# Rescheduling across engines: earlier cache-page loads, gating-weight splits moved to the Pool engine, later down-projection splits, and output transposes grouped by half

A Trainium2 kernel in raw Bass, reviewed for correctness before it was run.

## The reference

~~~python
import math
import functools
import jax
import jax.numpy as jnp
from jax import lax
import numpy as np
D_MODEL = 1024
BATCH = 1
SEQ = 512
DEPTH = 1
DEC_BATCH = 8
DEC_SEQ = 8
PAST_LEN = 2048
PAGE_SIZE = 128
N_HEADS = 8
HEAD_DIM = 128
HD_ATT = N_HEADS * HEAD_DIM
ATT_SCALE = HEAD_DIM ** -0.5
N_IDX_HEADS = 8
IDX_DIM = 64
IDX_SCALE = IDX_DIM ** -0.5 * N_IDX_HEADS ** -0.5
TOPK_MAX = 256
Q_BLOCK = 32
N_BUCKETS = 32
MAX_DISTANCE = 128
CHUNK = 128
SG_GROUPS = 8
SG_GROUP_DIM = 128
D_SG = SG_GROUPS * SG_GROUP_DIM
D_FF = 2816
CONV_W = 3
EPS = 1e-6
IN_SPLIT_SIZES = (HD_ATT, HD_ATT, HD_ATT, N_IDX_HEADS * IDX_DIM, N_IDX_HEADS, IDX_DIM, D_SG, D_SG, D_MODEL, D_MODEL)
W_IN_COLS = sum(IN_SPLIT_SIZES)
kernel_name = 'hybrid_dsa_gmlp_convffn_step'
def rmsnorm(x, g):
    xf = x.astype(jnp.float32)
    y = xf * lax.rsqrt(jnp.mean(xf * xf, axis=-1, keepdims=True) + EPS)
    return (y * g.astype(jnp.float32)).astype(x.dtype)
def rel_bucket(dist):
    n = jnp.maximum(dist, 0)
    max_exact = N_BUCKETS // 2
    nf = jnp.maximum(n, max_exact).astype(jnp.float32)
    large = max_exact + (jnp.log(nf / max_exact) / math.log(MAX_DISTANCE / max_exact)
                         * (N_BUCKETS - max_exact)).astype(jnp.int32)
    return jnp.where(n < max_exact, n, jnp.minimum(large, N_BUCKETS - 1))
def project(xn, w_in):
    B, T, _ = xn.shape
    h = xn @ w_in
    offs = np.cumsum(IN_SPLIT_SIZES)[:-1].tolist()
    q, k, v, iq, iw, ik, su, sv, ga, gb = jnp.split(h, offs, axis=-1)
    return (q.reshape(B, T, N_HEADS, HEAD_DIM), k.reshape(B, T, N_HEADS, HEAD_DIM),
            v.reshape(B, T, N_HEADS, HEAD_DIM), iq.reshape(B, T, N_IDX_HEADS, IDX_DIM),
            iw, ik, su, sv, ga, gb)
def dsa_select(iq, iw, ik, q_pos, topk):
    rel = jax.nn.relu(jnp.einsum('bthd,bsd->bths', iq, ik).astype(jnp.float32))
    score = jnp.einsum('bths,bth->bts', rel, iw.astype(jnp.float32)) * IDX_SCALE
    key_pos = jnp.arange(ik.shape[1], dtype=jnp.int32)
    score = jnp.where(key_pos[None, None, :] <= q_pos[None, :, None], score, -jnp.inf)
    _, idx = lax.top_k(score, topk)
    valid = idx <= q_pos[None, :, None]
    return idx, valid
def dsa_attend(q, k_sel, v_sel, idx, valid, q_pos, rel_bias):
    B, T = q.shape[:2]
    logits = jnp.einsum('bthd,btkhd->bthk', q, k_sel).astype(jnp.float32) * ATT_SCALE
    bias = rel_bias[rel_bucket(q_pos[None, :, None] - idx)]
    logits = logits + jnp.swapaxes(bias, -1, -2).astype(jnp.float32)
    logits = jnp.where(valid[:, :, None, :], logits, -jnp.inf)
    p = jax.nn.softmax(logits, axis=-1).astype(v_sel.dtype)
    out = jnp.einsum('bthk,btkhd->bthd', p, v_sel)
    return out.reshape(B, T, HD_ATT)
def dsa_prompt(q, k, v, iq, iw, ik, rel_bias):
    B, S = q.shape[:2]
    topk = min(TOPK_MAX, S // 4)
    gather = jax.vmap(lambda rows, ids: rows[ids])
    def block(i):
        s0 = i * Q_BLOCK
        qb = lax.dynamic_slice_in_dim(q, s0, Q_BLOCK, axis=1)
        iqb = lax.dynamic_slice_in_dim(iq, s0, Q_BLOCK, axis=1)
        iwb = lax.dynamic_slice_in_dim(iw, s0, Q_BLOCK, axis=1)
        q_pos = s0 + jnp.arange(Q_BLOCK, dtype=jnp.int32)
        idx, valid = dsa_select(iqb, iwb, ik, q_pos, topk)
        return dsa_attend(qb, gather(k, idx), gather(v, idx), idx, valid, q_pos, rel_bias)
    out = lax.map(block, jnp.arange(S // Q_BLOCK, dtype=jnp.int32))
    return jnp.swapaxes(out, 0, 1).reshape(B, S, HD_ATT)
def dsa_sample(q, k, v, iq, iw, ik, cache_k, cache_v, cache_idx_k, page_table, rel_bias):
    DB, DS = q.shape[:2]
    past = page_table.shape[1] * PAGE_SIZE
    topk = min(TOPK_MAX, (past + DS) // 4)
    ik_past = cache_idx_k[page_table].reshape(DB, past, IDX_DIM)
    ik_all = jnp.concatenate([ik_past.astype(ik.dtype), ik], axis=1)
    q_pos = past + jnp.arange(DS, dtype=jnp.int32)
    idx, valid = dsa_select(iq, iw, ik_all, q_pos, topk)
    is_past = (idx < past)[..., None, None]
    pidx = jnp.minimum(idx, past - 1)
    phys = jax.vmap(lambda pt, ids: pt[ids])(page_table, pidx // PAGE_SIZE)
    slot = pidx % PAGE_SIZE
    nidx = jnp.clip(idx - past, 0, DS - 1)
    gather = jax.vmap(lambda rows, ids: rows[ids])
    k_sel = jnp.where(is_past, cache_k[phys, slot].astype(k.dtype), gather(k, nidx))
    v_sel = jnp.where(is_past, cache_v[phys, slot].astype(v.dtype), gather(v, nidx))
    return dsa_attend(q, k_sel, v_sel, idx, valid, q_pos, rel_bias)
def spatial_gating(su, sv, g, w_s, b):
    B, T, _ = su.shape
    u = jax.nn.gelu(su)
    v = rmsnorm(jax.nn.gelu(sv), g)
    n_chunks = -(-T // CHUNK)
    pad = n_chunks * CHUNK - T
    vc = jnp.pad(v, ((0, 0), (0, pad), (0, 0))).reshape(B, n_chunks, CHUNK, SG_GROUPS, SG_GROUP_DIM)
    causal = jnp.tril(jnp.ones((CHUNK, CHUNK), dtype=bool))
    w_causal = jnp.where(causal[None], w_s, 0).astype(vc.dtype)
    s = jnp.einsum('gts,bcsgd->bctgd', w_causal, vc) + b.T[:, :, None]
    s = s.reshape(B, n_chunks * CHUNK, D_SG)[:, :T]
    return u * s, v
def conv_ffn(xn, conv_state, w_up, conv_w, conv_b, w_down):
    T = xn.shape[1]
    h = xn @ w_up
    hp = jnp.concatenate([conv_state.astype(h.dtype), h], axis=1)
    c = conv_b
    for j in range(CONV_W):
        c = c + conv_w[j] * hp[:, j:j + T]
    gate, val = jnp.split(c, 2, axis=-1)
    return (jax.nn.silu(gate) * val) @ w_down, hp[:, T:]
def trunk_layer(x, conv_state, attend, norm_mix_g, w_in, sg_norm_g, sg_w_s, sg_b, w_branch_a, w_branch_b,
                w_out, norm_ffn_g, w_up, ffn_conv_w, ffn_conv_b, w_down):
    xn = rmsnorm(x, norm_mix_g)
    q, k, v, iq, iw, ik, su, sv, ga, gb = project(xn, w_in)
    o_a = attend(q, k, v, iq, iw, ik)
    o_b, sg_v = spatial_gating(su, sv, sg_norm_g, sg_w_s, sg_b)
    merged = jax.nn.sigmoid(ga) * (o_a @ w_branch_a) + jax.nn.sigmoid(gb) * (o_b @ w_branch_b)
    x = x + merged @ w_out
    h, new_conv = conv_ffn(rmsnorm(x, norm_ffn_g), conv_state, w_up, ffn_conv_w, ffn_conv_b, w_down)
    return x + h, (k, v, ik, new_conv, sg_v)
def setup_inputs(seed: int = 0) -> dict:
    key = jax.random.key(seed)
    ks = jax.random.split(key, 24)
    f32 = jnp.float32
    n_pages = PAST_LEN // PAGE_SIZE
    n_used = DEC_BATCH * n_pages
    n_phys = n_used + n_used // 4
    def nrm(k, shape, scale=1.0):
        return jax.random.normal(k, shape, f32) * scale
    page_table = jax.random.permutation(ks[6], n_phys)[:n_used].reshape(DEC_BATCH, n_pages).astype(jnp.int32)
    return {
        'x_prompt': nrm(ks[0], (BATCH, SEQ, D_MODEL)),
        'x_sample': nrm(ks[1], (DEC_BATCH, DEC_SEQ, D_MODEL)),
        'cache_k': nrm(ks[2], (DEPTH, n_phys, PAGE_SIZE, N_HEADS, HEAD_DIM)),
        'cache_v': nrm(ks[3], (DEPTH, n_phys, PAGE_SIZE, N_HEADS, HEAD_DIM)),
        'cache_idx_k': nrm(ks[4], (DEPTH, n_phys, PAGE_SIZE, IDX_DIM)),
        'state_ffn_conv': nrm(ks[5], (DEPTH, DEC_BATCH, CONV_W - 1, 2 * D_FF)),
        'page_table': page_table,
        'rel_bias': nrm(ks[7], (N_BUCKETS, N_HEADS), 0.5),
        'norm_mix_g': 1.0 + nrm(ks[8], (DEPTH, D_MODEL), 0.05),
        'w_in': nrm(ks[9], (DEPTH, D_MODEL, W_IN_COLS), D_MODEL ** -0.5),
        'sg_norm_g': 1.0 + nrm(ks[10], (DEPTH, D_SG), 0.05),
        'sg_w_s': nrm(ks[11], (DEPTH, SG_GROUPS, CHUNK, CHUNK), CHUNK ** -0.5),
        'sg_b': 1.0 + nrm(ks[12], (DEPTH, SG_GROUPS, CHUNK), 0.05),
        'w_branch_a': nrm(ks[13], (DEPTH, HD_ATT, D_MODEL), HD_ATT ** -0.5),
        'w_branch_b': nrm(ks[14], (DEPTH, D_SG, D_MODEL), D_SG ** -0.5),
        'w_out': nrm(ks[15], (DEPTH, D_MODEL, D_MODEL), D_MODEL ** -0.5),
        'norm_ffn_g': 1.0 + nrm(ks[16], (DEPTH, D_MODEL), 0.05),
        'w_up': nrm(ks[17], (DEPTH, D_MODEL, 2 * D_FF), D_MODEL ** -0.5),
        'ffn_conv_w': nrm(ks[18], (DEPTH, CONV_W, 2 * D_FF), CONV_W ** -0.5),
        'ffn_conv_b': nrm(ks[19], (DEPTH, 2 * D_FF), 0.01),
        'w_down': nrm(ks[20], (DEPTH, D_FF, D_MODEL), D_FF ** -0.5),
        'norm_final_g': 1.0 + nrm(ks[21], (D_MODEL,), 0.05),
    }
def reference(x_prompt, x_sample, cache_k, cache_v, cache_idx_k, state_ffn_conv, page_table, rel_bias,
              norm_mix_g, w_in, sg_norm_g, sg_w_s, sg_b, w_branch_a, w_branch_b, w_out, norm_ffn_g,
              w_up, ffn_conv_w, ffn_conv_b, w_down, norm_final_g):
    yp, ys = x_prompt, x_sample
    kp_l, vp_l, ikp_l, cp_l = [], [], [], []
    ks_l, vs_l, iks_l, cs_l, sgs_l = [], [], [], [], []
    for l in range(DEPTH):
        lw = (norm_mix_g[l], w_in[l], sg_norm_g[l], sg_w_s[l], sg_b[l], w_branch_a[l], w_branch_b[l],
              w_out[l], norm_ffn_g[l], w_up[l], ffn_conv_w[l], ffn_conv_b[l], w_down[l])
        attend_p = functools.partial(dsa_prompt, rel_bias=rel_bias)
        attend_s = functools.partial(dsa_sample, cache_k=cache_k[l], cache_v=cache_v[l],
                                     cache_idx_k=cache_idx_k[l], page_table=page_table, rel_bias=rel_bias)
        conv0 = jnp.zeros((yp.shape[0], CONV_W - 1, 2 * D_FF), yp.dtype)
        yp, (kp, vp, ikp, cp, _) = trunk_layer(yp, conv0, attend_p, *lw)
        ys, (k_s, v_s, ik_s, c_s, sg_s) = trunk_layer(ys, state_ffn_conv[l], attend_s, *lw)
        kp_l.append(kp); vp_l.append(vp); ikp_l.append(ikp); cp_l.append(cp)
        ks_l.append(k_s); vs_l.append(v_s); iks_l.append(ik_s); cs_l.append(c_s); sgs_l.append(sg_s)
    y_prompt = rmsnorm(yp, norm_final_g)
    y_sample = rmsnorm(ys, norm_final_g)
    return (y_prompt, y_sample,
            jnp.stack(kp_l), jnp.stack(vp_l), jnp.stack(ikp_l), jnp.stack(cp_l),
            jnp.stack(ks_l), jnp.stack(vs_l), jnp.stack(iks_l), jnp.stack(cs_l), jnp.stack(sgs_l))
_drawn_inputs = setup_inputs
def setup_inputs(seed=0):
    import zlib
    import numpy as np
    out = dict(_drawn_inputs(seed))
    spreads = {}
    factors = {'sg_b': 3.138, 'ffn_conv_b': 8.0}
    for name, (base, spread) in spreads.items():
        noise = np.random.default_rng([zlib.crc32(name.encode()), seed]).standard_normal(out[name].shape)
        drawn = base * np.exp(spread * noise) if base else spread * noise
        out[name] = jnp.asarray(drawn.astype(out[name].dtype))
    for name, factor in factors.items():
        out[name] = (out[name] * factor).astype(out[name].dtype)
    return out
~~~

## The kernel before

This version passed the check below.

Parts that the change does not touch are left out, as marked.

~~~python
import math
from contextlib import ExitStack
import numpy as np
import concourse.bass as bass
from concourse import mybir
F32 = mybir.dt.float32
F32R = mybir.dt.float32r
I32 = mybir.dt.int32
ALU = mybir.AluOpType
ACT = mybir.ActivationFunctionType
AX_X = mybir.AxisListType.X
P = 128
D = 1024
KT = D // P
TP = 512
NB_, NS = 8, 8
TS = NB_ * NS
T = TP + TS
HALF = T // 2
R = 5
H, HD = 8, 128
IDX = 64
PAGE, NPAGES = 128, 16
PAST = PAGE * NPAGES
NKEY = PAST + NS
NPG = NPAGES + 1
NCOL = NPG * PAGE
FF = 2816
FB = FF // P
TOPK_P, TOPK_S = 128, 256
EPS = 1e-6
ATT_SCALE = HD ** -0.5
IDX_SCALE = IDX ** -0.5 * 8 ** -0.5
NEG = -float(2 ** 120)
MARK = -3.4028234663852886e38
ARENA = 16512
BIASW = 384
COL = dict(q=0, k=1024, v=2048, iq=3072, iw=3584, ik=3592, su=3656, sv=4680, ga=5704, gb=6728)
SP_OFF = [0, 128, 384, 768]
SP_COLS = 1280
_CONST = [('ident', 128), ('newcausal', 8), ('newblock', 64), ('caus', 128), ('bd', 64), ('rep', 64),
          ('swap', 128), ('dup', 128), ('selp', 512), ('selT', 256), ('hmask', 8), ('bucket', BIASW)]
KEPT = 6
# ... lines 44 to 47 left out
NCONST = _at
NKEPT = sum(w for _, w in _CONST[:KEPT])
def shape_constants():
# ... lines 51 to 73 left out
    put('newcausal', np.where(t[None, :] <= np.tile(t, NB_)[:, None], 0.0, NEG))
# ... lines 75 to 79 left out
    put('rep', (t[:, None] == np.tile(t, NB_)[None, :]).astype(np.float32))
# ... lines 81 to 85 left out
    put('bucket', hot)
    return c
def hybrid_kernel(nc, x_prompt, x_sample, cache_k, cache_v, cache_idx_k, state_ffn_conv, page_table, rel_bias,
                  norm_mix_g, w_in, sg_norm_g, sg_w_s, sg_b, w_branch_a, w_branch_b, w_out, norm_ffn_g,
# ... lines 90 to 93 left out
    bias_scr = nc.dram_tensor("bias_scratch", (P, H, BIASW), F32, kind="Internal").ap()
    mask_scr = nc.dram_tensor("mask_scratch", (TS, NCOL), F32, kind="Internal").ap()
    sv_scr = nc.dram_tensor("sv_scratch", (R, P, D), F32, kind="Internal").ap()
    side_scr = {k: nc.dram_tensor(f"{k}_scratch", (P, KT, T), F32, kind="Internal").ap() for k in ('ga', 'gb', 'su')}
    x_scr = [nc.dram_tensor(f"x_scratch{i}", (P, KT, T), F32, kind="Internal").ap() for i in range(2)]
# ... lines 99 to 110 left out
            self.uses[at] += 1
            self.at = 1 - at
    single, pair = Singles(4), Pairs()
    side = ([('sv', c, r) for c in range(4) for r in range(R)] + [('ga', c) for c in range(8)]
            + [('gb', c) for c in range(8)] + [('su', c) for c in range(8)])
    SIDE_B = [(1, 1), (1, 1), (1, 1), (1, 1), (1, 2), (1, 2), (1, 2), (1, 2)]
    SIDE_V = [{7: 1, 16: 1}] * 3 + [{4: 1, 10: 1, 16: 1}] * 2
    side_at, todo = {}, list(side)
    def put_side(place, n):
        side_at[place] = [todo.pop(0) for _ in range(n)]
    for h in range(H):
        for i in range(2):
            put_side(('B', h, i), SIDE_B[h][i])
    put_side(('start',), 3)
    for G in range(2):
        put_side(('softmax', G, 0), 1)
        put_side(('softmax', G, 1), 0)
        for b in range(4):
            for kp, n in SIDE_V[b + G].items():
                put_side(('V', G, b, kp), n)
    assert not todo
    for r in range(R):
        for q in range(2):
            single.add('x', r, q)
    single.add('vec')
# ... lines 136 to 147 left out
    for s in range(18):
        if s < 16:
            single.add('t', s)
        if 1 <= s < 17:
            single.add('s1', s - 1)
        if s >= 2 and s % 4 == 2:
            pair.add('ss', s // 4, at=0)
        if s % 2 == 1 and s < 16:
            pair.add('q', s // 2, at=1)
    single.add('s1n')
# ... lines 158 to 220 left out
    for c in range(8):
        pair.add('dn', c)
    single.add('ho', 0)
    single.add('ho', 1)
    for a in range(2):
        single.add('rms', 2, a)
    for r in range(R):
        for q in range(2):
            single.add('y', r, q)
    NW, NH = 3, 2
    chunks, slot_value, chunk_list = {}, [0] * NW, []
    def add_chunk(name, loads, last_tile):
        n = len(chunk_list)
        slot_value[n % NW] += 16 * loads
        chunks[name] = (n, slot_value[n % NW])
# ... lines 236 to 239 left out
    for k in 'qk':
        for i in range(4):
            add_chunk((k, i), 1, (k, 2 * i + 1))
    for k in ('v', 'sv'):
        for i in range(4):
            add_chunk((k, i), 1, (k, i, R - 1))
# ... lines 246 to 250 left out
    DOWN = [(0, 0), (1, 0), (0, 1), (1, 1)] + [(c, kh) for c in range(2, 8) for kh in range(2)]
    for c, kh in DOWN:
        add_chunk(('dn', c, kh), 1, ('dn', c))
    ctx = ExitStack()
    with ctx:
        def at(name, off, words, dt=F32, rows=P):
            return nc.alloc_sbuf_tensor_at(name, [rows, words], dt, offset=ARENA + 4 * off)
        def blocks(a, n):
            return a.rearrange("p (n c) -> p n c", n=n)
        BLK = KT * T
        o_st, o_vt, o_ones, o_ptab, o_cst = 0, 120, 320, 448, 576
# ... lines 262 to 275 left out
        ST = at("ST", o_st, 120)
        VT = at("VT", o_vt, 200)
        ones = at("ones", o_ones, P)
        PTAB = at("PTAB", o_ptab, NB_ * NPAGES, I32, 1)
        CST = at("CST", o_cst, NCONST)
        NBr = blocks(at("NBr", o_nbr, 272)[:, :], 2)
        W = [at(f"W{i}", o_w + 2048 * i, 2048) for i in range(NW)]
        WL = [at(f"WL{i}", o_w + 2048 * i, 2048, F32R) for i in range(NW)]
        WH = [at(f"WH{i}", o_wh + 2048 * i, 2048, F32R) for i in range(NH)]
        R1 = at("R1", o_r1, 9728)
        R2 = at("R2", o_r2, 4608)
        SR = at("SR", o_sr, NCOL)
        R3 = at("R3", o_r3, 7424)
        RB = at("RB", o_rb, 2048)
        IKWT = blocks(at("IKWT", o_ikw, 360)[:, :], 5)
        IWS = blocks(at("IWS", o_ikw + 360, 40)[:, :], 5)
# ... lines 292 to 307 left out
        GAT = blocks(at("GAT", o_xl, BLK)[:, :], KT)
        GBT = blocks(at("GBT", o_xh, BLK)[:, :], KT)
# ... lines 310 to 312 left out
        SQ = [blocks(at(f"SQ{i}", o, BLK)[:, :], KT) for i, o in enumerate((o_xh, o_r1, o_x))]
        YN = SQ[2]
        xT = [xT0, xT1, xT2]
        oaT, obT, mT = oa.whole, ob.whole, mg.whole
        NG = 18
        GA = [[at(f"G{i}{s}", o, 2 * T * n, d) for i, (o, n) in enumerate(((o_r1, NG), (o_xh, FB - NG)))]
              for s, d in (("", F32), ("_hilo", F32R))]
        o_conv = o_r1 + 2 * T * NG
        CV = at("CV", o_conv, 4752)
        RSF = at("RSF", o_conv + 4752, T)
        STH = at("STH", o_tmp, 1496)
        STG = at("STG", o_tmp, 2 * T)
# ... lines 325 to 335 left out
        XL = blocks(R1[:, 0:5120], 5)
        BV = blocks(R1[:, 5120:8192], H)
        RBB = blocks(R1[0:32, 8192:9216], H)
        VR = blocks(R1[:, 9216:9472], 2)
        RBT = R1[0:32, 9472:9480]
        iqT = blocks(R2[:, 0:2304], 4)
        IKW = R2[:, 2304:2880]
        IKPAD = blocks(R2[:, 2880:3904], 2)
        MS = R3[:, 0:SP_COLS]
        IQB = blocks(R3[:, 1280:1792], 4)
        IQSW = blocks(R3[:, 1792:2048], 4)
        IKN = [R3[:, 2048 + 512 * i:2560 + 512 * i].rearrange("p (j a d) -> p j a d", j=4, a=2) for i in range(4)]
        IKT = [R3[:, 4096 + 512 * i:4608 + 512 * i] for i in range(2)]
        RL = [R3[:, 5120 + 512 * i:5632 + 512 * i] for i in range(2)]
        RL2 = [R3[:, 6144 + 512 * i:6656 + 512 * i] for i in range(2)]
        SWM = blocks(R3[:, 7168:7424], 4)
        IKNEW = blocks(ST[:, 0:32], 4)
        RLN = ST[:, 32:64]
        TMP32 = blocks(ST[:, 64:96], 4)
        IWC = ST[:, 96:100]
# ... lines 356 to 358 left out
        RS = [SR[:, 0:T], RSF[:, :], RSF[:, :]]
        S = SR[0:TS, :]
        BT = blocks(RB[:, 0:2048], H)
        qT = blocks(R2[:, :], H)
        V = blocks(R1[:, 0:4096], 4)
        kT = blocks(R1[:, 4096:8704], H)
        Vn = R1[:, 8704:9728]
        MB = R3[:, 1280:2560]
        L = [R3[:, 2560 + 1280 * i:3840 + 1280 * i] for i in range(2)]
        PT = blocks(R3[:, 5120:7168], 4)
        KO = [R3[:, 5120 + 1024 * i:6144 + 1024 * i] for i in range(2)]
        ring = [R1[:, 1024 * i:1024 * i + 1024] for i in range(8)]
        LS = blocks(R2[:, 0:2 * NCOL], 2)
        OS = [blocks(R2[:, 256 * i:256 * i + 256], 2) for i in range(2)]
        MG = SR
        QN = blocks(R1[:, 8192:8704], H)
        NBd = [R2[:, 4352:4608], at("NBd1", o_ikw, 256)[:, :]]
        PTs = R3[:, 0:2 * NCOL].rearrange("p (g k c) -> p g k c", g=2, k=NPG)
        QZ = R3[:, 4352:6400].rearrange("p (h b c) -> p h b c", h=H, b=8)
        kTn = blocks(R3[:, 6400:7424], H)
        KTb = [blocks(RB[:, 1024 * i:1024 * i + 1024], H) for i in range(2)]
        SV = blocks(R1[:, 4608:9728], 5)
        SG = R3[:, 0:1024]
        SB = blocks(R3[:, 1024:2048], 8)
        WS = blocks(R3[:, 2048:3072], 8)
        WT = blocks(R3[:, 3072:4096], 8)
        BD = blocks(R3[0:TS, 4096:4608], 8)
        TMPS = [SR[:, 576 * i:576 * i + 576] for i in range(2)]
        JUNK = SR[:, 1152:2176]
        HPb = [[CV[:, 594 * (2 * i + k):594 * (2 * i + k) + 594] for k in range(2)] for i in range(2)]
        CB = [[CV[:, 2376 + 592 * (2 * i + k):2968 + 592 * (2 * i + k)] for k in range(2)] for i in range(2)]
        SRAW = blocks(R1[:, 5760:6528], 6)
        STT_ = STH[:, 0:704]
        HCP = STH[:, 704:792]
        HCS = STH[:, 792:1496]
        CO = blocks(RB[:, 0:896], 7)
        YO = blocks(R1[:, 0:1024 * R], R)
        MX = [ST[:, 24 + 16 * i:28 + 16 * i] for i in range(2)]
        NM = [ST[:, 28 + 16 * i:32 + 16 * i] for i in range(2)]
        SU = [ST[:, 32 + 16 * i:36 + 16 * i] for i in range(2)]
        RC = [ST[:, 36 + 16 * i:40 + 16 * i] for i in range(2)]
        SS = ST[:, 60:65]
        EARLY = ST[:, 112:114]
        PS = ctx.enter_context(nc.psum_tensor("PS", [P, 8, 512], F32))
        sems = {}
        def S_(name):
            if name not in sems:
                sems[name] = ctx.enter_context(nc.semaphore(name))
# ... lines 407 to 444 left out
        def drains(*n):
            return single_drained[single.slots[n][1]] if n in single.slots else pair_drained[pair.slots[n][0]]
        def width(r):
            return P if r < 4 else TS
        def chunk_used(e, n):
            name, last_tile = chunk_list[n]
            if name[0] == 'dn' and name[2] == 0:
                e.wait_ge(S_("down_halves"), name[1] + 1)
            else:
                filled(e, *last_tile)
        def page_freed(e, seq):
            if seq < 8:
                if seq == 0:
                    e.wait_ge(S_("ring_free"), 1)
                return
            G, kind, n = (seq - 8) // 128, (seq - 8) // 64 % 2, (seq - 8) % 64
            if kind == 0:
                e.wait_ge(single_filled, single.slots['kp', G, n, 1][0] + 1)
            else:
                e.wait_ge(S_("v_pages_used"), 64 * G + n + 1)
        def next_chunk(tile):
            n = chunk_of(tile)
            return chunk_list[n + NW][0] if chunk_list[n][1] == tile else None
        def chunk_of(tile):
            return chunks[(tile[0], tile[1])][0] if tile[0] == 'sv' else chunks[(tile[0], tile[1] // 2)][0]
        def chunk_words(name):
            return {'ikw': 72 * KT, 'dn': 11 * P}.get(name[0], 256 * KT)
        POOL_SPLITS = ('k', 'v')
        low_count, counts = {}, [0, 0]
        for name, _ in chunk_list:
            on_pool = name[0] in POOL_SPLITS
            counts[on_pool] += 1
            low_count[name] = (S_("low_ready_pool" if on_pool else "low_ready"), counts[on_pool])
        def split_low(e, *name):
            n, c = chunks[name][0], chunk_words(name)
            e.wait_ge(S_("high_ready"), n + 1)
            e.tensor_tensor(WL[n % NW][:, 0:c], W[n % NW][:, 0:c], WH[n % NH][:, 0:c].bitcast(F32),
                            ALU.subtract).then_inc(low_count[name][0], 1)
        def split_after(split):
            first, seen = {}, set()
            for n, (name, tile) in enumerate(chunk_list):
                kind = name[0]
                if kind == 'dn':
                    continue
                elif kind in ('v', 'sv'):
                    t = (kind, name[1], 0)
                elif kind == 'up':
# ... lines 492 to 497 left out
            def after(*tile):
                for n in first.get(tile, ()):
                    if n + 1 < len(chunk_list):
                        split(*chunk_list[n + 1][0])
            return after
        def page_id(e, b, kp):
            return e.value_load(PTAB[0:1, b * NPAGES + kp:b * NPAGES + kp + 1], min_val=0, max_val=n_phys - 1)
        def idx_pages(e, s, a):
            kc, p = s // 4, s % 4
# ... lines 507 to 511 left out
        def _(sp):
# ... lines 513 to 550 left out
            sp.dma_start(VR[28:72, 1, :], ffn_conv_b[0].rearrange("(f c) -> f c", c=P)).then_inc(S_("vec_in"), 16)
            sp.dma_start(RBT, rel_bias).then_inc(S_("rb_in"), 16)
            sp.dma_start(PTAB[:, :], page_table.rearrange("(o b) n -> o (b n)", o=1)).then_inc(S_("table_in"), 16)
            sp.dma_start(CST[:, NKEPT:NCONST], consts[:, NKEPT:NCONST]).then_inc(S_("consts_in"), 16)
# ... lines 555 to 576 left out
            for h in range(H):
                for i in range(2):
                    side_loads('B', h, i)
            def load_page(seq):
                if seq >= 256:
                    return
# ... lines 583 to 586 left out
                sp.dma_start(ring[seq % 8], (cache_k, cache_v)[kind][0, bass.ds(v, 1)]
                             .rearrange("o p h d -> (o p) (h d)")).then_inc(page_in[seq % 8], 16)
            side_loads('start')
            sp.wait_ge(S_("sample_mask"), 1)
# ... lines 591 to 607 left out
            for i in range(2):
                sp.wait_ge(S_(f"side_stored{i}"), 16 * len(side) // 2)
            sp.dma_start(GAT, side_scr['ga']).then_inc(S_("ga_back"), 16)
            sp.dma_start(GBT, side_scr['gb']).then_inc(S_("gb_back"), 16)
# ... lines 612 to 639 left out
            for c, kh in DOWN[:2]:
                load_chunk(('dn', c, kh))
            filled(sp, 'up', FB - 1, 1)
            sp.dma_start(xT2, x_scr[1]).then_inc(S_("x_back"), 16)
            for c, kh in DOWN[2:]:
                load_chunk(('dn', c, kh))
            sp.wait_ge(S_("conv_rows"), 1)
            filled(sp, 'ho', 1)
# ... lines 648 to 661 left out
        def _(pool):
# ... lines 663 to 666 left out
                pool.wait_ge(S_("pool_step"), steps[0])
            link(pool.memset(IKPAD[64:128, 0, :], 0.0))
            link(pool.memset(IKPAD[0:64, 1, :], 0.0))
            link(pool.memset(IQB[:, :, :], 0.0))
            pool.memset(ones[:, :], 1.0).then_inc(S_("ones_set"), 1)
            pool.wait_ge(S_("ones_set"), 1)
            pool.wait_ge(S_("table_in"), 16)
            for s in range(4):
                idx_pages(pool, s, 1)
            pool.wait_ge(S_("rb_in"), 16)
            pool.tensor_copy(RBB, RBT[:, :, None].broadcast_to([32, H, P])).then_inc(S_("rbb_set"), 1)
            pool.wait_ge(S_("rbb_set"), 1)
            drained(pool, 'bias', H - 1)
            link(pool.memset(Vn[64:128, :], 0.0))
            pool.dma_start(bias_scr, BV).then_inc(S_("bias_out"), 16)
            pool.wait_ge(S_("bias_out"), 16)
            pool.dma_start(BT, bass.AP(bias_scr.tensor, 127, [[H * BIASW - 1, P], [BIASW, H], [1, 256]]))\
                .then_inc(S_("bt_in"), 16)
# ... lines 685 to 692 left out
            for a in range(2):
                rows = slice(64 * a, 64 * a + 64)
                d = IQB[rows, :, 64 * a:64 * a + 64].rearrange("p q (m e t) -> p q m e t", m=4, e=2)
                o = iqT[rows, :, TP:T].rearrange("p m (q u t) -> p q m u t", q=4, u=2)[:, :, :, a, :]
                w = IQSW[rows, :, :].rearrange("p m (q u t) -> p q m u t", q=4, u=2)[:, :, :, a, :]
                link(pool.tensor_copy(d[:, :, :, a, :], o))
                link(pool.tensor_copy(d[:, :, :, 1 - a, :], w))
            pool.memset(ST[:, 110:111], 0.0).then_inc(S_("iqb_ready"), 1)
            pool.wait_ge(S_("iw_ready"), 1)
            pool.dma_start(ik_prompt[0, 0].rearrange("(r p) d -> p r d", p=P), IKWT[:, 0:4, 0:64])\
# ... lines 703 to 708 left out
            for i in range(4):
                split_low(pool, 'k', i)
            split_low(pool, 'v', 0)
            for r in range(R):
                drained(pool, 'kt', r, 1)
# ... lines 714 to 729 left out
            bias_mask(0)
            for i in range(1, 4):
                split_low(pool, 'v', i)
            drained(pool, 'v', 3, 4)
            pool.dma_start(v_prompt[0, 0].rearrange("(r p) h d -> p r (h d)", p=P), V).then_inc(S_("v_stored"), 16)
            pool.dma_start(v_sample[0].rearrange("b s h d -> (b s) (h d)"), Vn[0:TS, :]).then_inc(S_("v_stored"), 16)
            for h in range(1, H):
                bias_mask(h)
            filled(pool, 'pv', H - 1)
            drained(pool, 'pv', H - 1)
            link(pool.memset(QZ, 0.0))
            link(pool.memset(kTn, 0.0))
            for G in range(2):
                for c in range(4):
                    b = 4 * G + c
                    pool.tensor_copy(QZ[:, :, b, 8 * c:8 * c + 8], qT[:, :, TP + 8 * b:TP + 8 * b + 8])
            link(pool.tensor_copy(kTn[:, :, 0:TS], kT[:, :, TP:T]))
            link(pool.tensor_copy(QN, qT[:, :, TP:T]))
            pool.wait_ge(S_("v_stored"), 32)
            pool.wait_ge(S_("k_stored0"), 48)
            pool.wait_ge(S_("k_stored1"), 32)
            pool.wait_ge(S_("nbr_in"), 16 * 32)
            pool.wait_ge(S_("stored_pool"), 32)
            for g in range(2):
                pool.tensor_scalar(NBd[g][:, 0:128], NBr[:, g, 0:128], NBr[:, g, 0:1], None, ALU.subtract)
                pool.tensor_scalar(NBd[g][:, 128:192].rearrange("p (b t) -> p b t", b=8),
                                   NBr[:, g, None, 128:136].broadcast_to([P, 8, 8]), NBr[:, g, 0:1], None,
                                   ALU.subtract)
                link(pool.memset(NBd[g][:, 192:256], 0.0))
            pool.memset(ST[0:1, 110:111], 0.0).then_inc(S_("ring_free"), 1)
            drained(pool, 'kl', 0, NPG - 1)
            for j in range(4):
                pool.dma_start(MG[32 * j:32 * j + 32, :], mask_scr[32:64, :]).then_inc(S_("mask_in1"), 16)
            pool.wait_ge(S_("ws_in"), 16)
            pool.affine_select(out=WS, in_=WS, pattern=[[0, 8], [-1, P]], compare_op=ALU.is_ge, fill=0.0,
                               base=0, channel_multiplier=1).then_inc(S_("ws_causal"), 1)
# ... lines 766 to 801 left out
        def _(pe):
# ... lines 803 to 866 left out
            for k in range(KT):
                rms_sum(0, k)
            pe.wait_ge(S_("rbb_set"), 1)
            pe.wait_ge(S_("consts_in"), 16)
            for h in range(H):
# ... lines 872 to 960 left out
            def prompt_logits(h):
                for r in range(4):
                    claim(pe, 'pl', h, r)
                    done(pe.matmul(bank('pl', h, r)[:, 0:P * (r + 1)], qT[:, h, P * r:P * r + P],
                                   kT[:, h, 0:P * (r + 1)], start=True, stop=True), 'pl', h, r)
            prompt_logits(0)
            for h in range(H + 1):
# ... lines 968 to 971 left out
                if h:
                    drained(pe, 'pt', h - 1, 3)
                    claim(pe, 'pv', h - 1)
                    for s in range(4):
                        last = pe.matmul(bank('pv', h - 1)[:, P * s:TP], V[:, s, HD * (h - 1):HD * h],
                                         PT[:, s, P * s:TP], start=(s == 0), stop=(s == 3), skip_group_check=True)
                    done(last, 'pv', h - 1)
                if h < H:
                    sides('B', h, 1)
                    for r in range(4):
                        pe.wait_ge(S_("probs_ready"), 4 * h + r + 1)
                        claim(pe, 'pt', h, r)
                        for s in range(r + 1):
                            last = pe.transpose(bank('pt', h, r)[:, P * s:P * s + P],
                                                L[h % 2][:, SP_OFF[r] + P * s:SP_OFF[r] + P * s + P], ident)
                        done(last, 'pt', h, r)
            sides('start')
            pe.wait_ge(S_("ring_free"), 1)
            for G in range(2):
                for n in range(65):
                    if n < 64:
                        seq = 128 * G + n
                        pe.wait_ge(page_in[seq % 8], 16 * (seq // 8 + 1))
                        for u in range(2):
                            claim(pe, 'kp', G, n, u)
                            for i in range(4):
                                h = 4 * u + i
                                last = pe.transpose(bank('kp', G, n, u)[:, P * i:P * i + P],
                                                    ring[seq % 8][:, HD * h:HD * h + HD], ident)
                            done(last, 'kp', G, n, u)
                    if n:
                        kp, bb = (n - 1) // 4, (n - 1) % 4
                        if bb == 0:
                            claim(pe, 'kl', G, kp)
                        for u in range(2):
                            drained(pe, 'kp', G, n - 1, u)
                            for j in range(4):
                                h = 4 * u + j
                                last = pe.matmul(pbank('kl', G, kp)[32 * j:32 * j + 32, u, 0:P],
                                                 QZ[:, h, 4 * G + bb, :], KTb[(n - 1) % 2][:, h, :],
                                                 start=(bb == 0), stop=(bb == 3))
                        if bb == 3:
                            done(last, 'kl', G, kp)
                claim(pe, 'kl', G, NPG - 1)
                for u in range(2):
                    for j in range(4):
                        h = 4 * u + j
                        last = pe.matmul(pbank('kl', G, NPG - 1)[32 * j:32 * j + 32, u, 0:P],
                                         QN[:, h, 32 * G:32 * G + 32], kTn[:, h, :], start=True, stop=True)
                done(last, 'kl', G, NPG - 1)
                for g in range(2):
# ... lines 1023 to 1032 left out
                for b in range(4):
                    claim(pe, 'o', G, b)
                    for kp in range(NPG):
                        if kp < NPAGES:
                            seq = 128 * G + 64 + 16 * b + kp
                            pe.wait_ge(page_in[seq % 8], 16 * (seq // 8 + 1))
                            page = ring[seq % 8]
                        else:
# ... lines 1041 to 1102 left out
            def down(c, kh):
                hi, lo = split(('dn', c, kh), P, 11)
                if kh == 0:
                    claim(pe, 'dn', c)
                for a in range(2):
                    out, t = ptile('dn', c)[:, a, :], slice(HALF * a, HALF * a + HALF)
                    for k in range(11):
                        n = 11 * kh + k
                        if c == 0 and a == 0:
                            pe.wait_ge(S_("act_ready"), n + 1)
                        pe.matmul(out, hi[:, k, :], gated(n, 0)[:, t], start=(n == 0), stop=False)
# ... lines 1114 to 1117 left out
                else:
                    done(last, 'dn', c)
            for c, kh in DOWN:
                down(c, kh)
                if (c, kh) == (1, 1):
# ... lines 1123 to 1129 left out
                            last = pe.transpose(bank('ho', q)[0:m, P * i:P * i + P], src, ident)
                        done(last, 'ho', q)
                    rms_sum(2, 0)
                elif kh == 1 and c > 1:
                    rms_sum(2, c - 1)
            rms_sum(2, 7)
            pe.wait_ge(S_("xn_whole"), 24)
            for r in range(R):
                for q in range(2):
                    claim(pe, 'y', r, q)
                    for i in range(4):
                        last = pe.transpose(bank('y', r, q)[0:width(r), P * i:P * i + P],
                                            YN[:, 4 * q + i, P * r:P * r + width(r)], ident)
                    done(last, 'y', r, q)
        @block.scalar
        def _(act):
            def split_high(*name):
                n, value = chunks[name]
                act.wait_ge(weights_in[n % NW], value)
# ... lines 1149 to 1160 left out
            def high(x, k, ready, value, signal):
                act.wait_ge(S_(ready), value)
                act.activation(x.hi_block(k), x.whole_block(k), ACT.Copy).then_inc(S_(signal), 1)
            after = split_after(split_high)
            def side_tile(*tile):
                i = side.index(tile)
# ... lines 1167 to 1179 left out
                drained(act, *tile)
                act.dma_start(out, dst if kind == 'sv' else stage[i % 2]).then_inc(S_(f"side_stored{i % 2}"), 16)
            def sides(*place):
                for tile in side_at.get(place, ()):
                    side_tile(*tile)
            def query(c):
                after('q', c)
                filled(act, 'q', c)
                act.activation(halves(qT[:, c, :]), ptile('q', c), ACT.Copy, scale=ATT_SCALE).then_inc(drains('q', c), 1)
            for r in range(R):
                filled(act, 'x', r, 0)
# ... lines 1191 to 1262 left out
            for h in range(H + 1):
                if h < H:
                    sides('B', h, 0)
                if h:
                    filled(act, 'pv', h - 1)
                    if h == 1:
                        act.wait_ge(S_("x_out"), 16)
                    act.activation(oaT[:, h - 1, 0:TP], bank('pv', h - 1), ACT.Copy).then_inc(drains('pv', h - 1), 1)
                if h < H:
                    sides('B', h, 1)
                    if h == 0:
                        act.wait_ge(S_("k_stored0"), 48)
                        act.wait_ge(S_("k_stored1"), 32)
                    for r in range(4):
                        filled(act, 'pt', h, r)
# ... lines 1278 to 1326 left out
            for k in range(KT):
                high(xn2, k, "xn_whole", 8 + k + 1, "xn_high")
            def gated_high(f):
                act.wait_ge(S_("act_whole"), f + 1)
                act.activation(gated(f, 0), gated_whole(f), ACT.Copy).then_inc(S_("act_high"), 1)
            for f in range(FB):
                for k in range(2):
# ... lines 1334 to 1339 left out
                    act.activation(hp[:, 2:2 + HALF], pt[:, 0, 0:HALF], ACT.Copy)
                    act.activation(hp[:, 2 + HALF:514], pt[:, 1, 0:TP - HALF], ACT.Copy)
                    act.activation(hp[:, 514:594].rearrange("p (b c) -> p b c", b=8)[:, :, 2:10],
                                   pt[:, 1, TP - HALF:HALF].rearrange("p (b c) -> p b c", b=8), ACT.Copy)\
                        .then_inc(drains('up', f, k), 1)
                    if k == 1 and f:
                        gated_high(f - 1)
                    drained(act, 'up', f, k)
# ... lines 1348 to 1352 left out
                act.activation(CB[f % 2][0], CB[f % 2][0], ACT.Silu).then_inc(S_("silu_done"), 1)
            split_high('dn', *DOWN[1])
            gated_high(FB - 1)
            for i in (2, 3):
                split_high('dn', *DOWN[i])
            for c in range(8):
                for i in (2 * c + 4, 2 * c + 5):
                    if i < len(DOWN):
                        split_high('dn', *DOWN[i])
                square(2, 'dn', c)
            root(2)
            for r in range(R):
                filled(act, 'y', r, 0)
                act.activation(YO[0:width(r), r, 0:512], bank('y', r, 0)[0:width(r)], ACT.Copy)\
                    .then_inc(drains('y', r, 0), 1)
        @block.vector
        def _(dve):
# ... lines 1370 to 1374 left out
            def low(x, k, ready, value, signal):
                dve.wait_ge(S_(ready), value)
                dve.tensor_tensor(x.lo_block(k), x.whole_block(k), x.hi_block(k).bitcast(F32), ALU.subtract)\
                    .then_inc(S_(signal), 1)
            after = split_after(lambda *name: split_low(dve, *name) if name[0] not in POOL_SPLITS else None)
            def squares_low():
                for k in range(4, 8):
                    dve.tensor_tensor(SQ[0][:, k, :], xT0[:, k, :], xT0[:, k, :], ALU.mult)\
                        .then_inc(S_("squares_dve"), 1)
            def normalise(i, gcol):
# ... lines 1385 to 1390 left out
                def whole(k):
                    dst = YN if i == 2 else (xn1, xn2)[i].whole
                    dve.scalar_tensor_tensor(dst[:, k, :], xT[i][:, k, :], VT[:, gcol + k:gcol + k + 1], RS[i],
                                             ALU.mult, ALU.mult).then_inc(S_("xn_whole"), 1)
                for k in range(KT):
                    whole(k)
# ... lines 1397 to 1434 left out
            dve.tensor_tensor(TMP32, blocks(bank('iwrep')[:, 0:32], 4),
                              const('hmask')[:, None, :].broadcast_to([P, 4, 8]), ALU.mult).then_inc(drains('iwrep'), 1)
            drained(dve, 'iwrep')
            link(dve.tensor_reduce(IWC, TMP32, AX_X, ALU.add))
# ... lines 1439 to 1514 left out
            dve.tensor_tensor(S[:, PAST:PAST + TS].rearrange("p (b t) -> p b t", b=8),
                              const('newblock', TS).rearrange("p (b t) -> p b t", b=8),
                              M8[:, None, :].broadcast_to([TS, 8, 8]), ALU.add).then_inc(S_("sample_mask"), 1)
            def splits(*place):
                for tile in side_at.get(place, ()):
                    after(*tile)
            splits('start')
            for G in range(2):
# ... lines 1523 to 1529 left out
                for n in range(64):
                    filled(dve, 'kp', G, n, 1)
                    dve.tensor_copy(KTb[n % 2][:, 4:8, :], blocks(bank('kp', G, n, 1), 4))\
                        .then_inc(drains('kp', G, n, 1), 1)
                    if n % 4 == 0 and n:
                        logits(n // 4 - 1)
                    if n == 48:
                        drained(dve, 'kl', G, 11)
                        dve.tensor_reduce(EARLY, LS[:, :, 0:12 * P], AX_X, ALU.max)
                logits(15)
                logits(16)
                drained(dve, 'kl', G, 16)
                for g in range(2):
                    link(dve.tensor_tensor(LS[:, g, 1920:NCOL], LS[:, g, 1920:NCOL], NBd[g], ALU.add))
                link(dve.tensor_reduce(MX[0][:, 0:2], LS[:, :, 12 * P:NCOL], AX_X, ALU.max))
                link(dve.tensor_tensor(MX[0][:, 0:2], MX[0][:, 0:2], EARLY, ALU.max))
                dve.tensor_scalar(NM[0][:, 0:2], MX[0][:, 0:2], -1.0, None, ALU.mult).then_inc(S_("sample_max"), 1)
                splits('softmax', G, 0)
# ... lines 1548 to 1596 left out
            dve.tensor_tensor(BD.rearrange("p g (b t) -> p g b t", b=8),
                              bank('bd')[0:TS, 0:64].rearrange("p (g t) -> p g t", g=8)[:, :, None, :]
                              .broadcast_to([TS, 8, 8, 8]),
                              const('bd', TS).rearrange("p (b t) -> p b t", b=8)[:, None, :, :]
                              .broadcast_to([TS, 8, 8, 8]), ALU.mult).then_inc(drains('bd'), 1)
            drained(dve, 'bd')
            dve.memset(ST[0:1, 111:112], 0.0).then_inc(S_("bd_ready"), 1)
            for g in range(8):
                filled(dve, 'sg', g)
                if g >= 2:
                    dve.wait_ge(S_("ob_whole"), g - 1)
                dve.tensor_tensor(blocks(TMPS[g % 2][:, 0:TP], 4), blocks(bank('sg', g), 4),
                                  SB[:, g, None, :].broadcast_to([P, 4, P]), ALU.add).then_inc(drains('sg', g), 1)
                filled(dve, 'sgs', g)
                dve.tensor_tensor(blocks(TMPS[g % 2][:, TP:T], 8), blocks(bank('sgs', g)[:, 0:TS], 8),
                                  SB[:, g, None, 0:8].broadcast_to([P, 8, 8]), ALU.add).then_inc(drains('sgs', g), 1)
                if g:
                    low(ob, g - 1, "ob_high", g, "ob_split")
# ... lines 1615 to 1647 left out
            for f in range(FB):
# ... lines 1649 to 1660 left out
                a, (cg, cv) = gated_whole(f), CB[f % 2]
                dve.tensor_tensor(a[:, 0:TP], cg[:, 0:TP], cv[:, 0:TP], ALU.mult)
                dve.tensor_tensor(blocks(a[:, TP:T], 8), window(cg), window(cv), ALU.mult).then_inc(S_("act_whole"), 1)
                if f:
                    gated_low(f - 1)
            split_low(dve, 'dn', *DOWN[1])
            gated_low(FB - 1)
            for i in (2, 3):
                split_low(dve, 'dn', *DOWN[i])
            for c in range(8):
                for i in (2 * c + 4, 2 * c + 5):
                    if i < len(DOWN):
                        split_low(dve, 'dn', *DOWN[i])
                residual('dn', xT2, 32, c)
                if c == 1:
                    for q in range(2):
                        filled(dve, 'ho', q)
                        if q == 0:
                            dve.tensor_copy(CO[0:88, 0, :], bank('ho', 0)[0:88, 0:128])
# ... lines 1680 to 1688 left out
def window(c):
    return bass.AP(c.tensor, c.offset + 514, [c.ap[0], [10, 8], [1, 8]])
_INS = ['x_prompt', 'x_sample', 'cache_k', 'cache_v', 'cache_idx_k', 'state_ffn_conv', 'page_table', 'rel_bias',
        'norm_mix_g', 'w_in', 'sg_norm_g', 'sg_w_s', 'sg_b', 'w_branch_a', 'w_branch_b', 'w_out', 'norm_ffn_g',
        'w_up', 'ffn_conv_w', 'ffn_conv_b', 'w_down', 'norm_final_g']
_OUTS = [(1, TP, D), (NB_, NS, D), (1, 1, TP, H, HD), (1, 1, TP, H, HD), (1, 1, TP, IDX), (1, 1, 2, 2 * FF),
         (1, NB_, NS, H, HD), (1, NB_, NS, H, HD), (1, NB_, NS, IDX), (1, NB_, 2, 2 * FF), (1, NB_, NS, D)]
def kernel(**inputs):
    import concourse.bacc as _bacc
# ... lines 1698 to 1700 left out
    for name in _INS:
        a = np.ascontiguousarray(inputs[name])
        arrays[f"in_{name}"] = a
        args.append(nc.dram_tensor(f"in_{name}", a.shape, mybir.dt.from_np(a.dtype), kind="ExternalInput").ap())
    c = shape_constants()
    arrays["in_consts"] = c
    args.append(nc.dram_tensor("in_consts", c.shape, F32, kind="ExternalInput").ap())
    for i, shape in enumerate(_OUTS):
        args.append(nc.dram_tensor(f"out_{i}", shape, F32, kind="ExternalOutput").ap())
# ... lines 1710 to 1713 left out
~~~

## The change

The change shortens waits at several phase boundaries without altering the arithmetic. The first four cache pages load once V is dead. The one wide `ring_free` gate becomes three narrower signals: `ring_free` for kT, `sample_queries` for QZ, and `new_bias` for NBd. The low-part splits of the `sv` weights move from the Vector engine to Pool, between the bias masks. The down-projection splits are spread so that squares and residuals are not held up, and the final transposes start once half of YN is ready.

~~~diff
--- before.py
+++ after.py
@@ -113,9 +113,10 @@
     single, pair = Singles(4), Pairs()
     side = ([('sv', c, r) for c in range(4) for r in range(R)] + [('ga', c) for c in range(8)]
             + [('gb', c) for c in range(8)] + [('su', c) for c in range(8)])
     SIDE_B = [(1, 1), (1, 1), (1, 1), (1, 1), (1, 2), (1, 2), (1, 2), (1, 2)]
-    SIDE_V = [{7: 1, 16: 1}] * 3 + [{4: 1, 10: 1, 16: 1}] * 2
+    two, three = {7: 1, 16: 1}, {4: 1, 10: 1, 16: 1}
+    SIDE_V = [two, two, two, three, two, two, three, {3: 1, 8: 1, 13: 1}]
     side_at, todo = {}, list(side)
     def put_side(place, n):
         side_at[place] = [todo.pop(0) for _ in range(n)]
     for h in range(H):
@@ -125,9 +126,9 @@
     for G in range(2):
         put_side(('softmax', G, 0), 1)
         put_side(('softmax', G, 1), 0)
         for b in range(4):
-            for kp, n in SIDE_V[b + G].items():
+            for kp, n in SIDE_V[4 * G + b].items():
                 put_side(('V', G, b, kp), n)
     assert not todo
     for r in range(R):
         for q in range(2):
@@ -223,10 +224,10 @@
     single.add('ho', 0)
     single.add('ho', 1)
     for a in range(2):
         single.add('rms', 2, a)
-    for r in range(R):
-        for q in range(2):
+    for q in range(2):
+        for r in range(R):
             single.add('y', r, q)
     NW, NH = 3, 2
     chunks, slot_value, chunk_list = {}, [0] * NW, []
     def add_chunk(name, loads, last_tile):
@@ -454,8 +455,11 @@
                 filled(e, *last_tile)
         def page_freed(e, seq):
             if seq < 8:
                 if seq == 0:
+                    filled(e, 'pv', H - 1)
+                    e.wait_ge(S_("v_stored"), 32)
+                if seq == 4:
                     e.wait_ge(S_("ring_free"), 1)
                 return
             G, kind, n = (seq - 8) // 128, (seq - 8) // 64 % 2, (seq - 8) % 64
             if kind == 0:
@@ -468,9 +472,9 @@
         def chunk_of(tile):
             return chunks[(tile[0], tile[1])][0] if tile[0] == 'sv' else chunks[(tile[0], tile[1] // 2)][0]
         def chunk_words(name):
             return {'ikw': 72 * KT, 'dn': 11 * P}.get(name[0], 256 * KT)
-        POOL_SPLITS = ('k', 'v')
+        POOL_SPLITS = ('k', 'v', 'sv')
         low_count, counts = {}, [0, 0]
         for name, _ in chunk_list:
             on_pool = name[0] in POOL_SPLITS
             counts[on_pool] += 1
@@ -479,8 +483,10 @@
             n, c = chunks[name][0], chunk_words(name)
             e.wait_ge(S_("high_ready"), n + 1)
             e.tensor_tensor(WL[n % NW][:, 0:c], W[n % NW][:, 0:c], WH[n % NH][:, 0:c].bitcast(F32),
                             ALU.subtract).then_inc(low_count[name][0], 1)
+        def down_splits(c):
+            return (4 + c,) if c < 2 else (2 * c + 2, 2 * c + 3) if c < 7 else ()
         def split_after(split):
             first, seen = {}, set()
             for n, (name, tile) in enumerate(chunk_list):
                 kind = name[0]
@@ -669,14 +675,15 @@
             link(pool.memset(IKPAD[0:64, 1, :], 0.0))
             link(pool.memset(IQB[:, :, :], 0.0))
             pool.memset(ones[:, :], 1.0).then_inc(S_("ones_set"), 1)
             pool.wait_ge(S_("ones_set"), 1)
+            pool.wait_ge(S_("rb_in"), 16)
+            pool.tensor_copy(RBB, RBT[:, :, None].broadcast_to([32, H, P])).then_inc(S_("rbb_set"), 1)
+            pool.wait_ge(S_("rbb_set"), 1)
+            pool.wait_ge(S_("x_in4"), 16)
             pool.wait_ge(S_("table_in"), 16)
             for s in range(4):
                 idx_pages(pool, s, 1)
-            pool.wait_ge(S_("rb_in"), 16)
-            pool.tensor_copy(RBB, RBT[:, :, None].broadcast_to([32, H, P])).then_inc(S_("rbb_set"), 1)
-            pool.wait_ge(S_("rbb_set"), 1)
             drained(pool, 'bias', H - 1)
             link(pool.memset(Vn[64:128, :], 0.0))
             pool.dma_start(bias_scr, BV).then_inc(S_("bias_out"), 16)
             pool.wait_ge(S_("bias_out"), 16)
@@ -732,32 +739,34 @@
                 split_low(pool, 'v', i)
             drained(pool, 'v', 3, 4)
             pool.dma_start(v_prompt[0, 0].rearrange("(r p) h d -> p r (h d)", p=P), V).then_inc(S_("v_stored"), 16)
             pool.dma_start(v_sample[0].rearrange("b s h d -> (b s) (h d)"), Vn[0:TS, :]).then_inc(S_("v_stored"), 16)
+            split_low(pool, 'sv', 0)
             for h in range(1, H):
                 bias_mask(h)
+                if h % 2 and h < 7:
+                    split_low(pool, 'sv', (h + 1) // 2)
             filled(pool, 'pv', H - 1)
             drained(pool, 'pv', H - 1)
-            link(pool.memset(QZ, 0.0))
-            link(pool.memset(kTn, 0.0))
-            for G in range(2):
-                for c in range(4):
-                    b = 4 * G + c
-                    pool.tensor_copy(QZ[:, :, b, 8 * c:8 * c + 8], qT[:, :, TP + 8 * b:TP + 8 * b + 8])
+            pool.wait_ge(S_("k_stored0"), 48)
+            pool.wait_ge(S_("k_stored1"), 32)
+            link(pool.memset(kTn[:, :, TS:P], 0.0))
             link(pool.tensor_copy(kTn[:, :, 0:TS], kT[:, :, TP:T]))
             link(pool.tensor_copy(QN, qT[:, :, TP:T]))
-            pool.wait_ge(S_("v_stored"), 32)
-            pool.wait_ge(S_("k_stored0"), 48)
-            pool.wait_ge(S_("k_stored1"), 32)
+            pool.memset(ST[0:1, 110:111], 0.0).then_inc(S_("ring_free"), 1)
+            link(pool.memset(QZ, 0.0))
+            for b in range(NB_):
+                c = b % 4
+                last = pool.tensor_copy(QZ[:, :, b, 8 * c:8 * c + 8], qT[:, :, TP + 8 * b:TP + 8 * b + 8])
+            last.then_inc(S_("sample_queries"), 1)
             pool.wait_ge(S_("nbr_in"), 16 * 32)
             pool.wait_ge(S_("stored_pool"), 32)
             for g in range(2):
                 pool.tensor_scalar(NBd[g][:, 0:128], NBr[:, g, 0:128], NBr[:, g, 0:1], None, ALU.subtract)
                 pool.tensor_scalar(NBd[g][:, 128:192].rearrange("p (b t) -> p b t", b=8),
                                    NBr[:, g, None, 128:136].broadcast_to([P, 8, 8]), NBr[:, g, 0:1], None,
                                    ALU.subtract)
-                link(pool.memset(NBd[g][:, 192:256], 0.0))
-            pool.memset(ST[0:1, 110:111], 0.0).then_inc(S_("ring_free"), 1)
+                pool.memset(NBd[g][:, 192:256], 0.0).then_inc(S_("new_bias"), 1)
             drained(pool, 'kl', 0, NPG - 1)
             for j in range(4):
                 pool.dma_start(MG[32 * j:32 * j + 32, :], mask_scr[32:64, :]).then_inc(S_("mask_in1"), 16)
             pool.wait_ge(S_("ws_in"), 16)
@@ -985,9 +994,8 @@
                             last = pe.transpose(bank('pt', h, r)[:, P * s:P * s + P],
                                                 L[h % 2][:, SP_OFF[r] + P * s:SP_OFF[r] + P * s + P], ident)
                         done(last, 'pt', h, r)
             sides('start')
-            pe.wait_ge(S_("ring_free"), 1)
             for G in range(2):
                 for n in range(65):
                     if n < 64:
                         seq = 128 * G + n
@@ -998,8 +1006,10 @@
                                 h = 4 * u + i
                                 last = pe.transpose(bank('kp', G, n, u)[:, P * i:P * i + P],
                                                     ring[seq % 8][:, HD * h:HD * h + HD], ident)
                             done(last, 'kp', G, n, u)
+                    if (G, n) == (0, 1):
+                        pe.wait_ge(S_("sample_queries"), 1)
                     if n:
                         kp, bb = (n - 1) // 4, (n - 1) % 4
                         if bb == 0:
                             claim(pe, 'kl', G, kp)
@@ -1132,11 +1142,11 @@
                     rms_sum(2, 0)
                 elif kh == 1 and c > 1:
                     rms_sum(2, c - 1)
             rms_sum(2, 7)
-            pe.wait_ge(S_("xn_whole"), 24)
-            for r in range(R):
-                for q in range(2):
+            for q in range(2):
+                pe.wait_ge(S_("xn_whole"), 20 + 4 * q)
+                for r in range(R):
                     claim(pe, 'y', r, q)
                     for i in range(4):
                         last = pe.transpose(bank('y', r, q)[0:width(r), P * i:P * i + P],
                                             YN[:, 4 * q + i, P * r:P * r + width(r)], ident)
@@ -1355,11 +1365,10 @@
             gated_high(FB - 1)
             for i in (2, 3):
                 split_high('dn', *DOWN[i])
             for c in range(8):
-                for i in (2 * c + 4, 2 * c + 5):
-                    if i < len(DOWN):
-                        split_high('dn', *DOWN[i])
+                for i in down_splits(c):
+                    split_high('dn', *DOWN[i])
                 square(2, 'dn', c)
             root(2)
             for r in range(R):
                 filled(act, 'y', r, 0)
@@ -1537,8 +1546,10 @@
                         drained(dve, 'kl', G, 11)
                         dve.tensor_reduce(EARLY, LS[:, :, 0:12 * P], AX_X, ALU.max)
                 logits(15)
                 logits(16)
+                if G == 0:
+                    dve.wait_ge(S_("new_bias"), 2)
                 drained(dve, 'kl', G, 16)
                 for g in range(2):
                     link(dve.tensor_tensor(LS[:, g, 1920:NCOL], LS[:, g, 1920:NCOL], NBd[g], ALU.add))
                 link(dve.tensor_reduce(MX[0][:, 0:2], LS[:, :, 12 * P:NCOL], AX_X, ALU.max))
@@ -1667,11 +1678,10 @@
             gated_low(FB - 1)
             for i in (2, 3):
                 split_low(dve, 'dn', *DOWN[i])
             for c in range(8):
-                for i in (2 * c + 4, 2 * c + 5):
-                    if i < len(DOWN):
-                        split_low(dve, 'dn', *DOWN[i])
+                for i in down_splits(c):
+                    split_low(dve, 'dn', *DOWN[i])
                 residual('dn', xT2, 32, c)
                 if c == 1:
                     for q in range(2):
                         filled(dve, 'ho', q)
~~~

## The check

The check is the build for the chip, then a run in the instruction-level simulator with its race detector on. The run must end, and the outputs must be finite and agree with the reference within bounds. The ways it can end:

A. it passes
B. a data race: two accesses to the same memory (SBUF, PSUM or DRAM) that nothing orders, a PSUM bank conflict among them
C. a semaphore race: a wait that different increments can meet, or an increment or clear that is not ordered with a wait and can change what the wait sees
D. deadlock or hang: instructions wait on each other for ever, whether the build finds the cycle, the simulator stops, or the run times out
E. NaN or inf turns up in an output or on the way
F. wrong values: finite, but they differ from the reference by more than the check allows
G. a read of memory that was never written or still holds another tile's data, or an access out of bounds
H. the build refuses the kernel: no space, an operand or instruction that the hardware rules do not allow, or a check of the builder such as low-precision accumulation
I. the chip stops the program with an error

## The review, before the run

**Early pages.** `ring[0..3]` is R1[0:4096], exactly V. SP now waits `filled(e, 'pv', H - 1)` (PE finished with V) and `v_stored` at 32 (both stores finished). `ring[4..7]` is R1[4096:8192], inside kT (4096:8704). Loads from seq 4 wait for `ring_free`, which follows the linked kTn and QN copies. QN (8192:8704) overwrites part of kT[7], but the kTn copy is linked before it. Vn (8704:9728) lies outside the ring. Safe.

**kTn and QZ.** The memset now covers only `kTn[:, :, TS:P]`, and the copy fills 0:TS, so all 128 columns are written. Both k_stored waits now precede any write over KO. QZ is cleared with `link` before its eight copies.

**PE without `ring_free`.** The kp transposes need only `page_in`. KTb overlays BT, whose last reader should be `bias_mask(7)`. Head 7's probabilities need that mask, so it precedes pv 7 and therefore page 0. The first `kl` matmul follows the `sample_queries` wait. That signal sits on the last QZ copy, after the linked kTn and QN copies. DVE's LS writes over qT follow `kl`, hence follow every Pool read of qT.

**NBd.** Two `new_bias` increments meet one wait for 2, before the only reader. The `tensor_scalar` writes carry no increment and rely on in-order completion, as they did before ahead of `link(memset)`.

**Least trusted place.** NBd[0] is R2[4352:4608]. qT[:, 7, 512:576] is R2[4544:4608], the same words as NBd[0][:, 192:256]. The QZ copies read those words, and the NBd memset later overwrites them. Pool no longer waits for the copies in between; `nbr_in` and `stored_pool` do not order them. The old code had links there. This is a write after a read on one in-order queue. It has equal partitions, so each Pool core meets its own read first, and two `tensor_scalar` instructions stand between. The Trainium skill's GPSIMD page warns of reading what a different core wrote, which is not this case. It is a hazard only if the detector treats same-engine write-after-read as unordered.

**`sv` splits.** `low_ready_pool` counts k 1–4, v 5–8, sv 9–12, and Pool issues them in that order. PE first needs sv1 at ('B',2,1), sv2 at ('B',4,1) and sv3 at ('B',6,1). Pool splits them after masks 1, 3 and 5. Their high parts come from ACT at ('B',0,0), ('B',2,1) and ('B',4,1), none of which needs a later mask. There is no cycle. WH and W reuse remains gated by PE's use, which waits for the Pool split. DVE skips `sv` but still splits ga 0.

**Down splits.** `down_splits` yields 4; 5; 6,7; 8,9; 10,11; 12,13; 14,15; none. Every index 4..15 appears once, in order. For c ≥ 2, split 2c+2 waits for PE's (c,0). That needs the split of index 2c, already done, and the `rms_sum` before it needs square c−2, also done. Split 2c+3 waits for dn c, whose weights are ready and whose slot needs only residual c−2. DVE uses the same order. No deadlock.

**Outputs.** `xn_whole` reaches 20 after YN blocks 0..3 and 24 after all eight, matching `20 + 4 * q`. Slot order and PE order both became q-outer. Banks now pass between ACT and DVE, but each PE claim orders the drains. ACT's five q=0 drains free the banks needed by q=1.

**Side tiles.** 20 + 3 + 2 + 9 + 10 = 44, so `assert not todo` holds. Only the last batch's positions really change: 4, 10, 16 become 3, 8, 13, all within the 17 steps.

**Pool start.** The RBB copy only moves earlier. `x_in4` must be an existing load semaphore, whose increment lies in omitted SP code. The name fits R = 5 row tiles. If it were missing, Pool would hang.

**Numerics.** The same subtraction runs on another engine; k and v already use it there.

Chances: A 71, B 14, C 3, D 6, E 1, F 2, G 1, H 1, I 1.

Forecast: A

## The result

The version failed with a data race.

~~~text
RaceCondition: Single-core race (core 0)
WRITE(R2_64) without proper synchronization with prior op READ(R2_64) which is Pool instruction #189, but this WRITE is only synchronized with Pool instructions through #188.
Prior Instruction I-6197 :  PL TensorCopy wait:S[pool_step]>=12 out=[dt.float32@R3_66_set+4352:[[7424, 128], [256, 8], [1, 8]]] in=[dt.float32@R2_64_set+512:[[4608, 128], [576, 8], [1, 8]]] 
Current Instruction I-6209 :  PL Memset out=[dt.float32@R2_64_set+4544:[[4608, 128], [1, 64]]] mode=Const constant=0  update:S[new_bias]++1
~~~

## The repair

A later version passed the same check. Against the failing version:

~~~diff
--- before.py
+++ after.py
@@ -752,18 +752,19 @@
             link(pool.memset(kTn[:, :, TS:P], 0.0))
             link(pool.tensor_copy(kTn[:, :, 0:TS], kT[:, :, TP:T]))
             link(pool.tensor_copy(QN, qT[:, :, TP:T]))
             pool.memset(ST[0:1, 110:111], 0.0).then_inc(S_("ring_free"), 1)
             link(pool.memset(QZ, 0.0))
             for b in range(NB_):
                 c = b % 4
                 last = pool.tensor_copy(QZ[:, :, b, 8 * c:8 * c + 8], qT[:, :, TP + 8 * b:TP + 8 * b + 8])
             last.then_inc(S_("sample_queries"), 1)
+            pool.wait_ge(S_("sample_queries"), 1)
             pool.wait_ge(S_("nbr_in"), 16 * 32)
             pool.wait_ge(S_("stored_pool"), 32)
             for g in range(2):
                 pool.tensor_scalar(NBd[g][:, 0:128], NBr[:, g, 0:128], NBr[:, g, 0:1], None, ALU.subtract)
                 pool.tensor_scalar(NBd[g][:, 128:192].rearrange("p (b t) -> p b t", b=8),
                                    NBr[:, g, None, 128:136].broadcast_to([P, 8, 8]), NBr[:, g, 0:1], None,
                                    ALU.subtract)
                 pool.memset(NBd[g][:, 192:256], 0.0).then_inc(S_("new_bias"), 1)
             drained(pool, 'kl', 0, NPG - 1)
~~~

## Why

**The two accesses.** The prior instruction in the message reads `R2_64_set+512` with steps `[576, 8], [1, 8]` and writes `R3_66_set+4352`. QZ starts at R3 word 4352 and qT covers R2 as eight blocks of 576 words. This is therefore the first trip, b = 0, of `last = pool.tensor_copy(QZ[:, :, b, 8 * c:8 * c + 8], qT[:, :, TP + 8 * b:TP + 8 * b + 8])`.

For head 7 it reads from 512 + 7·576 = 4544, so words 4544 to 4551.

The current instruction is a memset of 64 words at R2 word 4544. `NBd[0]` is `R2[:, 4352:4608]`, so this is the g = 0 trip of `pool.memset(NBd[g][:, 192:256], 0.0).then_inc(S_("new_bias"), 1)`. It zeroes words 4544 to 4607.

Those 64 words are head 7's sample queries, which the eight copies read in groups of eight. All eight copies conflict with the memset by the same arithmetic, and the tool names the first. The `tensor_scalar` writes for g = 0 cover words 4352 to 4543, which no QZ copy reads. `NBd[1]` lies elsewhere.

**Why nothing orders them.** The detector wants a semaphore wait or an explicit drain even between two conflicting instructions on Pool. A wait on a later Pool compute instruction covers all earlier Pool compute instructions, which is what "synchronized with Pool instructions through #188" expresses.

In the version before, the copies came first. `link(pool.tensor_copy(kTn[:, :, 0:TS], kT[:, :, TP:T]))` and `link(pool.tensor_copy(QN, qT[:, :, TP:T]))` followed, and NBd was written after those. Waiting on the later linked copies also covered the QZ copies.

The change moved both linked copies ahead of the QZ copies, so that `ring_free` could rise sooner. The last link before the memset is now `link(pool.memset(QZ, 0.0))`. The first copy carries `wait:S[pool_step]>=12`, and it is #189. #188 is then most likely the linked memset, though the message does not print it.

The last QZ copy increments `sample_queries`, but in the failing version only PE waits for it. The waits on `nbr_in` and `stored_pool` stand between the copies and the memset. The message shows that they do not extend Pool's knowledge past #188.

**The repair.** It is one line: `pool.wait_ge(S_("sample_queries"), 1)`, directly after the increment. The increment sits on the last copy (b = 7), so the wait covers all eight and every NBd write comes after it. That is a real ordering, not a suppressed report.

The repair touches nothing else. The early page loads, the `sv` splits on Pool, `down_splits`, the regrouped output transposes and the unlinked NBd memset all stay, and that version passes. None of them had to change for the check to pass. The NBd memset is one of the two accesses, but a `link` on it would wait after it and so would not order it behind the copies.

**Not settled.** The evidence does not show whether the values would have come out right without the wait, since the run stopped at the race.

## On a chip

Probably only the checker objects here, but no chip run is shown. The Trainium skill's GPSIMD page says each Pool core serves its own 16 partitions and starts the next instruction when its share of the current one is done. Its measured hazard concerns partitions written by a different core, while both accesses here span the same 128 partitions; if the memset did overtake a read, that copy would put zeros into QZ in place of some of head 7's sample queries.

## The review in hindsight

The review found the cause and chose another letter. It named the words, the two instructions, the missing wait and the fact that "The old code had links there." It then dismissed them: "This is a write after a read on one in-order queue" and "It is a hazard only if the detector treats same-engine write-after-read as unordered." That condition was left open, and only 14 went to B.

The kernel's own code pointed to the answer. QN is R1[8192:8704] and overlaps kT[7], which the kTn copy reads. That is also a Pool write after a Pool read over equal partitions, and the code puts a `link` between them. The review had just relied on it: "QN (8192:8704) overwrites part of kT[7], but the kTn copy is linked before it." The same hazard without a link a few lines later should have had the same standard applied. The argument from equal partitions and from two `tensor_scalar` instructions in between concerns the chip, whereas the check includes a race detector that asks for a wait.

The passing repair keeps the other places the review called safe.

## What to carry to other kernels

When instructions on one engine are reordered, list which earlier instructions each self-wait covered by coming after them. A copy without its own signal may have been ordered only by a later linked one. Then look for buffers that overlay what the moved instructions read, and compare word ranges. Here the race detector counted a write after a read on the same Pool queue as a race because no semaphore wait covered the read, and a signal that only another engine waited for did not supply that wait.
